# A change to a kernel

A Trainium2 kernel in raw Bass. Each change is traced through the code before it is run; then its result is given, and at the end why.

## The inputs

From the reference program:

~~~python
D_MODEL = 1024
BATCH = 1
SEQ = 512
DEPTH = 2
CHUNK = 64
Q_BLOCK = 128
A_HEADS = 8
A_HEAD_DIM = 64
A_WIDTH = A_HEADS * A_HEAD_DIM
IDX_HEADS = 8
IDX_DIM = 64
TOPK_MAX = 256
B_HEADS = 8
B_Q_LORA = 384
B_KV_LORA = 256
B_NOPE = 64
B_ROPE = 32
B_QK = B_NOPE + B_ROPE
B_V = 64
B_WIDTH = B_HEADS * B_V
ROPE_BASE = 10000.0
REL_BUCKETS = 32
REL_MAX_DIST = 128
D_FF = 2816
CONV_W = 3
EPS = 1e-6
IN_SIZES = (A_WIDTH, A_WIDTH, A_WIDTH,
            IDX_HEADS * IDX_DIM, IDX_DIM, IDX_HEADS,
            B_Q_LORA, B_KV_LORA, B_ROPE,
            D_MODEL, D_MODEL)
IN_COLS = 3 * A_WIDTH + IDX_HEADS * IDX_DIM + IDX_DIM + IDX_HEADS + B_Q_LORA + B_KV_LORA + B_ROPE + 2 * D_MODEL
DEPTH_2 = 1
HEAD_DIM = 64
DIL_PATTERNS = ((128, 1), (512, 4), (2048, 16))
DIL_BLOCK = 128
B_KV_HEADS = 2
B_GROUP = B_HEADS // B_KV_HEADS
CMP_LEN = 32
CMP_STRIDE = 16
CMP_HIDDEN = 128
SEL_BLOCK = 64
SEL_TOPN = 16
SEL_Q_CHUNK = 64
CMP_OVERLAP = (1.0, 2.0, 2.0, 2.0, 1.0)
WIN_LEN = 512
def setup_inputs(seed=0):
    out = dict(first_inputs(seed))
    for name, value in second_inputs(seed + 1).items():
        if name != "x":
            out[name + "_2"] = value
    return out
def setup_inputs(seed=0):
    import zlib
    import numpy as np
    out = dict(_drawn_inputs(seed))
    spreads = {}
    factors = {'rel_bias': 4.186,
     'norm_mix': 2.941,
     'a_q_norm': 8.0,
     'a_k_norm': 8.0,
     'b_cq_norm': 8.0,
     'b_ckv_norm': 8.0,
     'b_q_norm': 8.0,
     'b_k_norm': 8.0,
     'b_gate': 8.0,
     'conv_b': 4.359,
     'norm1_g_2': 8.0,
     'rel_bias_2': 5.532,
     'cmp_k_b1_2': 23.528,
     'cmp_v_b1_2': 64.0,
     'norm2_g_2': 4.819,
     'norm_f_g_2': 7.439}
    for name, (base, spread) in spreads.items():
        noise = np.random.default_rng([zlib.crc32(name.encode()), seed]).standard_normal(out[name].shape)
        drawn = base * np.exp(spread * noise) if base else spread * noise
        out[name] = jnp.asarray(drawn.astype(out[name].dtype))
    for name, factor in factors.items():
        out[name] = (out[name] * factor).astype(out[name].dtype)
    return out
~~~

## The kernel

This version passes the check below. Parts that the changes do not touch are left out, as marked.

~~~python
from contextlib import ExitStack
import numpy as np
import concourse.bass as bass
from concourse import mybir
F32 = mybir.dt.float32
F32R = mybir.dt.float32r
ALU = mybir.AluOpType
ACT = mybir.ActivationFunctionType
P = 128
S = 512
D = 1024
DC = D // P
LAYERS = 2
HEADS = 8
HD = 64
TOPK = 128
QL, KVL = 384, 256
QLC, KVLC = QL // P, KVL // P
# ... lines 19 to 21 left out
QB = S // P
# ... lines 23 to 29 left out
WT = 8
RING = 4
SPLIT = 2
HALVES = ((0, 12), (12, 10))
ARENA = 62
WIN = 2 * P * 2 + P
# ... lines 36 to 61 left out
C_EPS = C_VALID + 1
C_PERM = C_EPS + 1
C_COS = C_PERM + P
# ... lines 65 to 72 stand in the diff
W2_TILES = sum(W2_BLOCKS.values()) // WT
assert W1_TILES % RING == 0 and W2_TILES % RING == 0
INDEX = [(b, h) for b in range(1, QB) for h in range(HEADS)]
# ... lines 76 to 86 left out
SPREADS_A = [(k, c) for c in range(4) for k in ("qa", "ka")]
SPREADS = ["cq", "ckv"] + SPREADS_B + SPREADS_A
SPREAD_AT = {k: n for n, k in enumerate(SPREADS)}
# ... lines 90 to 105 stand in the diff
        t += [(("down", part, j), "v") for j in range(DC)]
    return t
# ... lines 108 to 122 left out
LAG_TURN, LAG_PV, SLOTS, PROBS = 3, 4, 4, 8
# ... lines 124 to 134 left out
MIX, FFN = 0, 1
# ... lines 136 to 138 left out
        self.square_added = sem("square_added")
# ... lines 140 to 155 left out
        count = {"v": 0, "a": 0}
# ... lines 157 to 160 left out
        self.tiles = len(tiles)
        self.count = count
        self.turns = len(items)
        self.pairs = len(items) // 2
        self.groups = len([0 for n in range(self.pairs) if closes(items[2 * n])])
        self.tile_done = sem(name + "tile_done")
        self.taken = {"v": sem(name + "tile_taken_v"), "a": sem(name + "tile_taken_a")}
# ... lines 168 to 174 left out
        self.pv_taken = sem(name + "pv_taken")
    def tile_no(self, key):
        return self.index[key]
    def wait_done(self, eng, L, key):
        eng.wait_ge(self.tile_done, L * self.tiles + self.index[key] + 1)
    def wait_taken(self, eng, L, key):
        who, c = self.release[self.index[key]]
        eng.wait_ge(self.taken[who], L * self.count[who] + c)
def cols(ap, first, n=1):
    return ap[:, first:first + n]
def two_blocks_kernel(nc, x_t, stream, par1, par2, consts, rows32, rows8, tables, spread, out_t, rows, scratch):
    with ExitStack() as ctx:
        def sb(name, shape, dt=F32):
            return ctx.enter_context(nc.sbuf_tensor(name, shape, dt))
        def sem(name):
            return ctx.enter_context(nc.semaphore(name))
        ring = sb("weight_ring", [P, RING, WT * P])
# ... lines 192 to 194 left out
        cst = sb("cst", [P, C_N])
# ... lines 196 to 198 left out
        sq = sb("sq", [P, 3, S])
# ... lines 200 to 202 left out
        newton = sb("newton", [P, S])
        work = sb("work", [P, 6, S])
        small = sb("small", [P, 128])
        tab = sb("tab", [32, 3 * HEADS])
        ident_r = sb("ident_r", [P, P], F32R)
        with nc.sbuf_tensor("arena", [P, ARENA, S], F32) as arena:
            pass
        arena_r = sb("arena_r", [P, ARENA, S], F32R)
        psum = [ctx.enter_context(nc.psum_tensor(f"out_tile{i}", [P, S], F32)) for i in range(4)]
        turn = [ctx.enter_context(nc.psum_tensor(f"turned{i}", [P, S], F32)) for i in range(2)]
        stat = [ctx.enter_context(nc.psum_tensor(f"stat{i}", [P, S], F32)) for i in range(2)]
        def chunks(first, n):
            return arena[:, first:first + n, :]
        def parts(hi, lo, step=1):
            def at(k, cols=slice(0, S), rows=slice(0, P)):
                return arena_r[rows, hi(k) if callable(hi) else hi + k * step, cols], \
                    arena_r[rows, lo(k) if callable(lo) else lo + k * step, cols]
            return at
        qa, ka, va, vb = chunks(0, 4), chunks(4, 4), chunks(8, 4), chunks(12, 4)
        h_mix = parts(24, 54)
        qn, qr, kn, kr = chunks(16, 4), chunks(20, 2), chunks(32, 4), chunks(22, 2)
        turned1 = chunks(54, 2 * SLOTS)
        strips = chunks(24, 8)
        qi, ki = chunks(32, 4), chunks(36, 1)
        misc, kr_all = chunks(37, 1), chunks(38, 1)
        rows_hi = arena_r[:, 39, :]
        cq, ckv = parts(40, 43), parts(46, 48)
# ... lines 230 to 233 left out
        mix_rstd = chunks(53, 1)
        y_a = parts(4, 0)
        y_b = parts(16, 32)
        h_ffn = parts(36, 44)
        merged = parts(8, 54)
        hid = (0, 12)
        aq, ak, av, bq = chunks(0, 4), chunks(4, 4), chunks(8, 4), chunks(12, 4)
        kc, vc = parts(32, 34), parts(36, 38)
        gelu = parts(40, 42)
        k_cmp, v_cmp = chunks(44, 1), chunks(45, 1)
        gates = arena[:, 46, 0:QB * 24].rearrange("p (b n) -> p b n", n=24)
# ... lines 245 to 251 stand in the diff
        bias_parts = ((stat[1], 0, HEADS, 0, 0, S), (psum[2], 0, 2 * HEADS, HEADS, WIN, S),
                      (psum[3], 0, HEADS, 0, S, WIN - S), (psum[3], WIN - S, 2 * HEADS, HEADS, WIN + S, WIN - S))
        ident = cols(cst, C_ID, P)
# ... lines 255 to 257 left out
        eps = cols(cst, C_EPS)
        wi = small[:, 0:32].rearrange("p (b h) -> p b h", h=HEADS)
        negmax, rsum, rinv = small[:, 32:40], small[:, 40:48], small[:, 48:56]
        top8 = small[:, 56:64]
        A = Section(sem, "one_", LAYERS, plan_first(), ITEMS_1)
        B = Section(sem, "two_", 1, plan_second(), ITEMS_2)
        norms = Norms(sem)
        landed = [sem(f"weights_landed{i}") for i in range(RING)]
        weights_begun = sem("weights_begun")
# ... lines 267 to 299 left out
        scaled = sem("scaled")
        load_first = sem("load_first")
        weights_hi = sem("weights_hi")
        weights_split = sem("weights_split")
# ... lines 304 to 323 left out
        def plain(eng):
            eng.sem_inc(waited, 1)
        @block.sync
        def _(sp):
            total = LAYERS * W1_TILES + W2_TILES
# ... lines 329 to 336 stand in the diff
                for s in range(RING):
                    sp.wait_ge(weights_split, i * RING + (s - RING + 1))
                    sp.dma_start(ring[:, s, :], stream[i * RING + s]).then_inc(landed[s], 16)
            for s in range(RING):
                sp.wait_ge(landed[s], 16 * (total // RING))
            for c in range(DC):
                sp.wait_ge(out_ready, c + 1)
                sp.dma_start(out_t[:, c, :], arena[:, c, :]).then_inc(out_done, 16)
            sp.wait_ge(out_done, 16 * DC)
        @block.tensor
        def _(pe):
            state = {"block": 0, "begin": False}
# ... lines 349 to 355 left out
            def stage(sec, L, tiles, base):
                def weight(i=None, per=0, wide=1):
                    b = state["block"]
                    state["block"] += wide
                    n, at = b // WT, slice(b % WT * P, (b % WT + wide) * P)
                    if b % WT == 0:
                        value = L * tiles + (base + n + 1)
                        if i is not None:
                            value = value + i * per
                        pe.wait_ge(weights_split, value)
                        state["begin"] = True
                    return w_hi[:, n % SPLIT, at], w_lo[:, n % SPLIT, at]
# ... lines 368 to 373 left out
                def linear(key, rhs, nk, m=P, ready=None, signal=h_ready):
                    ps = bank(key)
                    for k in range(nk):
                        w = weight()
                        if ready is not None:
                            pe.wait_ge(signal, ready + (k + 1))
                        ins = matmul(ps[0:m, :], (w[0][:, 0:m], w[1][:, 0:m]), rhs(k), start=(k == 0), stop=(k == nk - 1))
                    ins.then_inc(sec.tile_done, 1)
                def linear_pair(keys, rhs, nk, ready=None, signal=h_ready, beside={}, used=False):
                    banks = [bank(key) for key in keys]
                    for k in range(nk):
                        if k in beside:
                            beside[k]()
                        for ps in banks:
                            w = weight()
                            if ready is not None and ps is banks[0]:
                                pe.wait_ge(signal, ready + (k + 1))
                            ins = matmul(ps[:, :], w, rhs(k), start=(k == 0), stop=(k == nk - 1))
                            if k == nk - 1:
                                ins.then_inc(sec.tile_done, 1)
                        if used and k < nk - 1:
                            ins.then_inc(h_used, 1)
# ... lines 396 to 452 left out
                def attention(score, values, turned, keys, beside={}):
                    items, group = sec.items, 0
                    for i in range(sec.pairs + LAG_PV):
# ... lines 456 to 471 left out
                        if i >= LAG_PV:
                            m = i - LAG_PV
                            pair = items[2 * m:2 * m + 2]
                            _, _, b = pair[0]
# ... lines 476 to 487 left out
                            group += closes(pair[0])
                def linear_tiles(key, rhs, nk, ready=None, signal=None):
                    linear_pair((key(0), key(1)), rhs, nk, ready=ready, signal=signal)
# ... lines 491 to 496 stand in the diff
                pe.matmul(bank[0:rows_n, to:to + width], tab[:, table:table + rows_n], onehot[:, at:at + width],
                          start=True, stop=True).then_inc(rows_done, 1)
            with pe.Fori(0, LAYERS) as L:
                state["block"] = 0
                weight, bank, lines, token_major, norm_sum, attention, linear_tiles, sums = stage(A, L, W1_TILES, 0)
                linear, linear_pair = lines
# ... lines 503 to 509 left out
                ps = bank(("wi",))
                A.wait_taken(pe, L, ("misc",))
                plain(pe)
# ... lines 513 to 518 stand in the diff
                    if key == ("ckv", 0):
                        latent_sums("cq", QLC, 0)
                    for q in index_batch(n):
                        b, h = INDEX[q]
                        r = slice(h % 2 * HD, h % 2 * HD + HD)
                        pe.matmul(bank(("idx", b, h))[:, 0:(b + 1) * P], qi[r, h // 2, b * P:(b + 1) * P],
                                  ki[r, 0, 0:(b + 1) * P], start=True, stop=True).then_inc(A.tile_done, 1)
# ... lines 526 to 572 left out
                token_major("va", h_mix, DC, beside={1: last_keys, 2: spread_b(4), 3: spread_b(5), 5: spread_a(0),
                                                     6: spread_a(1), 7: spread_a(2)})
# ... lines 575 to 580 stand in the diff
                def values_over():
                    A.wait_taken(pe, L, ("vb", QB - 1))
                    plain(pe)
                def score1(banks, pair):
# ... lines 585 to 605 left out
                    if (h, b) == (0, 1):
                        pe.wait_ge(selected, L * (QB - 1) + QB - 1)
                        plain(pe)
                    for e in range(2):
                        pe.matmul(banks[e][:, keys], ident_r[:, :], sel_r[:, b - 1, keys], start=False, stop=True)\
                          .then_inc(A.tile_done, 1)
                def values1(item, k):
# ... lines 613 to 629 stand in the diff
                    v0, at = A.release[n0][1], state["block"]
                    if part == 0:
                        linear_pair((("up", 0), ("up", 1)), h_ffn, DC, ready=L * 5 * DC + 3 * DC,
# ... lines 633 to 635 left out
                    with pe.Fori(1 - part, n // 2) as i:
                        for s in (0, 2):
                            pe.wait_ge(A.taken["v"], L * A.count["v"] + i * 4 + (v0 + s - 3))
                            for k in range(DC):
                                for e in range(2):
# ... lines 641 to 643 left out
                                    if k == DC - 1:
# ... lines 645 to 657 stand in the diff
            linear, linear_pair = lines
            linear_pair((("aq", 0), ("aq", 1)), h_mix, DC, ready=LAYERS * 5 * DC,
# ... lines 660 to 716 left out
            def values2(item, k):
# ... lines 718 to 722 left out
                    return v_cmp[0:NCMP, 0, g * HD:(g + 1) * HD]
# ... lines 724 to 732 stand in the diff
                pe.wait_ge(B.taken["v"], v0)
# ... lines 734 to 750 left out
                linear_tiles(lambda j: ("down", part, j), parts(*hid), n, LAYERS * FC + first, hid_done)
            norm_sum(LAYERS + 1, MIX)
        @block.scalar
        def _(act):
# ... lines 755 to 763 left out
            def load_strips(dst, t, signal):
                act.wait_ge(rows_out, 16 * (t + 1))
                row = P * (WIN - 1)
# ... lines 767 to 773 left out
            def raw_upper(base, k, gain, dst):
# ... lines 775 to 779 left out
                act.activation(turn[k % 2][:, :], x[:, k, :], ACT.Identity, scale=gain(k)).then_inc(raw_done, 1)
            def root(L, which):
                norms.wait_summed(act, L, which)
# ... lines 783 to 788 stand in the diff
                    act.wait_ge(row_used, L * len(SQUARES) + n - SQUARE_SLOTS + 1)
                act.activation(row_slot(key), src, ACT.Square, scale=WIDTHS[key[0]] ** -0.5).then_inc(row_square, 1)
            def row_root_of(L, norm, rows=P):
                n = ROW_NORMS.index(norm)
                act.wait_ge(row_used, L * len(SQUARES) + SQUARE_AT[dict(lat=("ckv", 1), qk=("ka", 3), b=("kn", 3))[norm]] + 1)
# ... lines 794 to 810 left out
            def take(sec, L, key, dst, rows=P):
                act.activation(dst, psum[sec.tile_no(key) % 4][0:rows, :], ACT.Copy).then_inc(sec.taken["a"], 1)
# ... lines 813 to 842 left out
            with act.Fori(0, LAYERS) as L:
                def take_tile(key, dst, rows=P):
                    A.wait_done(act, L, key)
                    take(A, L, key, dst, rows)
                def square_and_take(key, dst):
                    A.wait_done(act, L, key)
                    row_square_of(L, key, psum[A.tile_no(key) % 4][:, :])
# ... lines 850 to 861 stand in the diff
                    m = ("cq", "ckv").index(name)
                    for k in range(n):
                        count = L * (QLC + KVLC) + m * QLC + k + 1
                        act.wait_ge(latent_raw, count)
# ... lines 866 to 882 left out
                    act.activation(qr[:, r, :], psum[A.tile_no(("uqr", r)) % 4][:, :], ACT.Copy).then_inc(rope_raw, 1)
# ... lines 884 to 890 left out
                for c in range(4):
                    square_and_take(("kn", c), kn[:, c, :])
                row_root_of(L, "b")
# ... lines 894 to 905 stand in the diff
                        A.wait_done(act, L, (name, j))
# ... lines 907 to 909 left out
                        act.activation(work[:, 2 * (j % 2) + g, :], psum[A.tile_no((name, j)) % 4][:, :], ACT.Sigmoid,
                                       bias=p1[:, bass.ds(c, 1)]).then_inc(A.taken["a"], 1)
                for k in range(DC):
                    A.wait_taken(act, L, ("out", k))
# ... lines 914 to 921 stand in the diff
                    with act.Fori(0, n // 2) as i:
                        for s in range(4):
                            act.wait_ge(A.tile_done, L * A.tiles + i * 4 + (n0 + s + 1))
                            c = L * PC_N + i * 16 + (PC_CONV + 8 * first + 4 * s)
                            act.activation(work[:, s, :], psum[(n0 + s) % 4][:, :], ACT.Identity,
                                           scale=p1[:, bass.ds(c + 2, 1)], bias=p1[:, bass.ds(c + 3, 1)])\
# ... lines 928 to 946 left out
            act.activation(k_cmp[:, 0, 0:64], psum[B.tile_no(("kcmp",)) % 4][:, 0:64], ACT.Copy)\
               .then_inc(B.taken["a"], 1)
            B.wait_done(act, 0, ("vcmp",))
            act.activation(v_cmp[0:NCMP, 0, 0:P], psum[B.tile_no(("vcmp",)) % 4][0:NCMP, 0:P], ACT.Copy)\
               .then_inc(B.taken["a"], 1)
            B.wait_taken(act, 0, ("vcmp",))
# ... lines 953 to 958 stand in the diff
            for k in range(DC):
                B.wait_taken(act, 0, ("out", k))
# ... lines 961 to 969 stand in the diff
                    for s in (0, 2):
                        act.wait_ge(B.tile_done, i * 4 + (n0 + s + 1))
                        act.activation(work[:, s, :], psum[(n0 + s) % 4][:, :], ACT.Silu).then_inc(B.taken["a"], 1)
                    act.wait_ge(hid_done, i * 2 + (LAYERS * FC + first + 2))
            for k in range(DC):
                B.wait_taken(act, 0, ("down", 1, k))
# ... lines 976 to 978 left out
        def _(dve):
            def took(ins, sec):
                ins.then_inc(sec.taken["v"], 1)
            def tile(sec, L, key):
                sec.wait_done(dve, L, key)
                return psum[sec.tile_no(key) % 4]
# ... lines 985 to 1012 left out
            def spread_wait(L, key):
                n = SPREAD_AT[key]
                dve.wait_ge(spread_done, L * len(SPREADS) + n + 1)
                return turn[n % 2][:, :]
            def apply_rows(L, key, dst, src, gain):
# ... lines 1018 to 1029 stand in the diff
                dve.wait_ge(raw_done, count + (k + 1))
                plain(dve)
                dve.tensor_tensor(lo, turn[k % 2][:, :], hi.bitcast(F32), ALU.subtract).then_inc(h_ready, 1)
            def residual(sec, L, key, norm=None, raw=None):
                for j in range(DC + 1):
                    if j < DC:
                        took(dve.tensor_tensor(x[:, j, :], tile(sec, L, key(j))[:, :], x[:, j, :], ALU.add), sec)
                    if raw and j >= 1:
# ... lines 1038 to 1043 stand in the diff
                    plain(dve)
                    dve.tensor_tensor(ps, ps, scale, ALU.mult).then_inc(scaled, 1)
# ... lines 1046 to 1060 left out
            def attention(sec, L, bias, width, gate, target, beside):
                items, group = sec.items, 0
                for i in range(sec.pairs + LAG_PV):
# ... lines 1064 to 1073 left out
                    if 1 <= i <= sec.pairs:
# ... lines 1075 to 1080 left out
                        if kind == "cmp" and b == 0:
                            dve.drain()
                            ins = dve.tensor_tensor(rinv[:, c:c + 2], rinv[:, c:c + 2],
# ... lines 1084 to 1088 left out
                        scale = gate(items[n])
                        dve.tensor_scalar(part, part, column, scale, ALU.mult,
                                          ALU.bypass if scale is None else ALU.mult).then_inc(sec.prob_odd, 1)
                    if i >= LAG_PV and closes(items[2 * (i - LAG_PV)]):
                        m = i - LAG_PV
                        kind, h, _ = items[2 * m]
                        dve.wait_ge(sec.pv_done, L * sec.pairs + m + 1)
                        split(stat[group % 2][:, :], target(kind, h // 2)).then_inc(sec.pv_taken, 1)
                        group += 1
            def p1col(L, c, rows=P):
# ... lines 1099 to 1105 stand in the diff
                                         in1=rowmask[0:rows_n, at:at + width], op0=ALU.mult, op1=ALU.add)\
                   .then_inc(rows_ready, 1)
# ... lines 1108 to 1121 left out
                dve.tensor_tensor(pos[:, 1, :, twice], p2[:, P2_POS:P2_POS + 16], pos[:, 0, :, twice].bitcast(F32),
                                  ALU.subtract)
# ... lines 1124 to 1130 stand in the diff
                def add_index(n):
                    for q in index_batch(n):
                        b, h = INDEX[q]
                        w = (b + 1) * P
                        total, rel = sel[:, b - 1, 0:w], psum[A.tile_no(("idx", b, h)) % 4][:, 0:w]
# ... lines 1136 to 1162 left out
                def latent_input(name, n, column, dst):
                    m, factor = ("cq", "ckv").index(name), spread_wait(L, name)
                    for k in range(n + 1):
                        if k < n:
# ... lines 1167 to 1169 left out
                            ins = dve.scalar_tensor_tensor(out=latent_bank(name, k), in0=chunk, scalar=p1col(L, column + k),
# ... lines 1171 to 1175 left out
                        if k >= 1:
                            hi, lo = dst(k - 1)
                            dve.wait_ge(latent_hi, L * (QLC + KVLC) + m * QLC + k)
                            ins = dve.tensor_tensor(lo, latent_bank(name, k - 1), hi.bitcast(F32), ALU.subtract)
# ... lines 1180 to 1236 left out
                    took(dve.tensor_tensor(work[:, 5, :], tile(A, L, ("pb", j))[:, :], work[:, 2 * (j % 2) + 1, :],
                                           ALU.mult), A)
                    A.wait_taken(dve, L, ("ga", j))
                    took(dve.tensor_tensor(work[:, 4, :], tile(A, L, ("pa", j))[:, :], work[:, 2 * (j % 2), :],
                                           ALU.mult), A)
# ... lines 1242 to 1251 left out
                    n0 = A.tile_no(("up", 2 * first))
# ... lines 1253 to 1279 left out
                    ps = tile(B, 0, ("aq", c))[:, :]
# ... lines 1281 to 1287 left out
            for name, buf in (("kc", kc), ("vc", vc)):
                for g in range(2):
# ... lines 1290 to 1299 left out
                    for n, (p, h, q) in enumerate(zip(places[1], places[0], sources)):
                        ins = dve.tensor_tensor(p, q, h.bitcast(F32), ALU.subtract)
# ... lines 1302 to 1329 left out
                took(dve.tensor_scalar(aq[:, c, :], tile(B, 0, ("aq", c))[:, :], -HD ** -0.5, None, ALU.mult), B)
            for c in range(4):
                took(dve.tensor_copy(ak[:, c, :], tile(B, 0, ("ak", c))[:, :]), B)
            for b in range(QB):
                took(dve.tensor_copy(av[:, b, :], tile(B, 0, ("av", b))[:, :]), B)
            for c in range(4):
                took(dve.tensor_scalar(bq[:, c, :], tile(B, 0, ("bq", c))[:, :], -HD ** -0.5, None, ALU.mult), B)
# ... lines 1337 to 1347 left out
            def strips_landed(i):
                if i == 0:
                    dve.wait_ge(strips_branch_in, 16)
                if B.items[2 * min(i, B.pairs - 1)][0] == "A":
# ... lines 1352 to 1358 stand in the diff
                       lambda kept: scale_pair(B, 0, (("gate", 0), ("upp", 0)), kept))
            for part, (first, n) in enumerate(HALVES):
                n0 = B.tile_no(("gate", first))
                a0 = B.release[n0][1] - 1
                with dve.Fori(0, n // 2) as i:
                    for s in (1, 3):
                        dve.wait_ge(B.tile_done, i * 4 + (n0 + s + 1))
# ... lines 1366 to 1373 left out
            for k in range(DC):
                dve.scalar_tensor_tensor(out=arena[:, k, :], in0=x[:, k, :], scalar=cols(p2, P2_NF + k),
                                         in1=last, op0=ALU.mult, op1=ALU.mult)\
# ... lines 1377 to 1396 stand in the diff
                plain(pool)
                part = prob(n, NCMP if kind == "cmp" else (b + 1) * P)
# ... lines 1399 to 1411 stand in the diff
                pool.memset(maskb[:, :], 0.0).then_inc(maskb_ready, 1)
# ... lines 1413 to 1438 stand in the diff
                    normalise(B, 0, n, None)
                    continue
                if (kind, h, b) == ("cmp", 0, 0):
                    pool.wait_ge(gates_ready, 1)
                    plain(pool)
# ... lines 1444 to 1454 stand in the diff
    nf = np.maximum(n, 1).astype(np.float32)
    large = exact + (np.log(nf / exact) / np.float32(np.log(128 / exact)) * (nb - exact)).astype(np.int32)
# ... lines 1457 to 1505 left out
def _blocks(w, order="col", width=P):
    k = w.shape[0] // P
    n = -(-w.shape[1] // width)
    out = np.zeros((n, k, P, P), w.dtype)
    for j in range(n):
        part = w[:, j * width:(j + 1) * width]
        out[j, :, :, :part.shape[1]] = part.reshape(k, P, part.shape[1])
    if order == "row":
        out = out.transpose(1, 0, 2, 3)
    return out.reshape(n * k, P, P)
def _paired(blocks, k):
    first = blocks[:2 * k].reshape(2, k, P, P).transpose(1, 0, 2, 3).reshape(-1, P, P)
    return np.concatenate([first, blocks[2 * k:]])
def _merge(pa, pb, ga, gb):
    out = []
# ... lines 1521 to 1527 stand in the diff
    for at, n in HALVES:
# ... lines 1529 to 1533 left out
    return np.concatenate([w, w], axis=1)
def _columns(v):
    return v.reshape(-1, P).T
def _stream(a):
    parts = []
    for l in range(LAYERS):
        z = a["w_in"][l]
        sizes = (512, 512, 512, 512, 64, 8, QL, KVL, ROPE, D, D)
        qa, ka, va, qi, ki, wi, cq, ckv, kr, ga, gb = np.split(z, np.cumsum(sizes)[:-1], axis=1)
# ... lines 1543 to 1546 left out
        parts += [_blocks(uq[:, :, HD:].reshape(QL, -1)), _blocks(uq[:, :, :HD].reshape(QL, -1))]
# ... lines 1548 to 1557 stand in the diff
    def groups(w):
        return np.concatenate([_blocks(_twice(w[:, g * HD:(g + 1) * HD])) for g in range(2)])
    w2k, w2v = a["cmp_k_w2_2"][0], a["cmp_v_w2_2"][0]
# ... lines 1561 to 1567 stand in the diff
    assert b.shape[0] == WT * (LAYERS * W1_TILES + W2_TILES)
    return np.ascontiguousarray(b.reshape(-1, WT, P, P).transpose(0, 2, 1, 3)).reshape(-1, P, WT * P)
def _parameters(a):
    p = np.zeros((P, LAYERS, PC_N), np.float32)
    for l in range(LAYERS):
# ... lines 1573 to 1578 left out
        for gain, plain, turned in ((a["b_q_norm"][l], PC_BQ, PC_BQR), (a["b_k_norm"][l], PC_BK, PC_BKR)):
            q[:, plain], q[:, turned] = np.tile(gain[:HD], 2), np.tile(gain[HD:], 4)
# ... lines 1581 to 1590 left out
def kernel(**inputs):
# ... lines 1592 to 1595 left out
    consts, rows32, rows8 = _constants()
# ... lines 1597 to 1612 left out
    rows = nc.dram_tensor("bias_kept", (3 * HEADS, WIN), F32, kind="Internal").ap()
# ... lines 1614 to 1617 left out
~~~

## The check

Each version is built for the chip and then run in the instruction-level simulator with its race detector on. The run must end, and the outputs must be finite and agree with the reference within bounds. A version can fail by a data race, a semaphore race, a deadlock, NaN or inf, wrong values, a read of memory that it has not written, or a refusal by the build. The simulator fills memory that was never written with NaN and refuses most reads of bytes that still belong to an earlier tile.

## Change 1, to the kernel above

~~~diff
--- before.py
+++ after.py
@@ -65,8 +65,8 @@
 C_SIN = C_COS + S
 C_CMP = C_SIN + S
 C_N = C_CMP + QB * 32
-W1_BLOCKS = dict(qi=32, misc=8, ki=8, cq=24, ckv=16, qa=32, uqr=6, uqn=12, kn=8, fill=6, ka=32, va=32, vb=8, merge=192,
-                 out=64, up=352, down=176, pad=16)
+W1_BLOCKS = dict(qi=32, misc=8, ki=8, cq=24, ckv=16, qa=32, uqr=6, uqn=12, kn=8, fill=6, ka=32, va=32, vb=8, pad=16, merge=192,
+                 out=64, up=352, down=176)
 W1_TILES = sum(W1_BLOCKS.values()) // WT
 W2_BLOCKS = dict(aq0=16, kc=16, vc=16, w1=32, w2=2, padw=6, ksl=16, kw=16, v2=32, aq=16, ak=32, av=32, bq=32, out=64,
                  up=352, down=176, pad=8)
@@ -90,16 +90,18 @@
 def index_batch(n):
     return range(sum(INDEX_COUNT[:n]), sum(INDEX_COUNT[:n + 1]))
 def plan_first():
-    t = [(("qi", c), "a") for c in range(4)] + [(("misc",), "a"), (("ki",), "a"), (("wi",), "v")]
+    t = [(("qi", c), "v" if c < 2 else "a") for c in range(4)] + [(("misc",), "a"), (("ki",), "a"), (("wi",), "v")]
     for n, key in enumerate(BESIDE_INDEX):
         t += [(key, "a")] + [(("idx",) + INDEX[q], "v") for q in index_batch(n)]
     t += [(("krr",), "v"), (("krp",), "v")] + [(("uqr", r), "v") for r in range(2)]
     t += [(("qn", 0), "a")] + [(("qp", r), "v") for r in range(2)] + [(("qn", c), "a") for c in range(1, 4)]
     t += [(("kn", c), "a") for c in range(4)] + [(("ka", c), "a") for c in range(4)]
     t += [(("va", b), "a") for b in range(QB)] + [(("vb", b), "a") for b in range(QB)]
+    t += [(("none", n), "a") for n in range(2)]
     t += attention_tiles(ITEMS_1)
     for j in range(DC):
-        t += [(("pb", j), "v"), (("pa", j), "v"), (("gb", j), "a"), (("ga", j), "a")]
+        projections, gates = [(("pb", j), "v"), (("pa", j), "v")], [(("gb", j), "a"), (("ga", j), "a")]
+        t += gates + projections if j else projections + gates
     t += [(("out", j), "v") for j in range(DC)]
     for part, (first, n) in enumerate(HALVES):
         t += [(("up", j), "v") for j in range(2 * first, 2 * (first + n))]
@@ -245,7 +247,7 @@
         ksl, kw, v2 = chunks(47, 2), chunks(49, 2), chunks(51, 2)
         turned2 = chunks(16, 2 * SLOTS)
         strips_b = chunks(32, 8)
-        y_2 = parts(lambda k: 4 + k if k < 4 else 8 + k, lambda k: k if k < 4 else 50 + k)
+        y_2 = parts(lambda k: 12 + k if k < 4 else k, lambda k: 54 + k if k < 4 else k - 4)
         onehot = arena[0:32, 44:47, :].rearrange("p a b -> p (a b)")
         rowmask = arena[0:2 * HEADS, 47:50, :].rearrange("p a b -> p (a b)")
         biasrow = arena[0:2 * HEADS, 0:3, :].rearrange("p a b -> p (a b)")
@@ -329,8 +331,10 @@
             for i in range(XPARTS):
                 part = slice(i * DC // XPARTS, (i + 1) * DC // XPARTS)
                 sp.dma_start(x[:, part, :], x_t[:, part, :]).then_inc(load_x[i], 16)
-            sp.dma_start(cst[:, 0:C_COS], consts[:, 0:C_COS]).then_inc(load_first, 16)
-            for s in range(RING):
+                if i == 1:
+                    sp.dma_start(cst[:, 0:C_COS], consts[:, 0:C_COS]).then_inc(load_first, 16)
+                    sp.dma_start(ring[:, 0, :], stream[0]).then_inc(landed[0], 16)
+            for s in range(1, RING):
                 sp.dma_start(ring[:, s, :], stream[s]).then_inc(landed[s], 16)
             sp.dma_start(cst[:, C_COS:C_N], consts[:, C_COS:C_N]).then_inc(load_cst, 16)
             with sp.Fori(1, total // RING) as i:
@@ -491,6 +495,7 @@
                     for j in range(2, DC):
                         linear(key(j), rhs, nk)
                 return weight, bank, (linear, linear_pair), token_major, norm_sum, attention, linear_tiles, row_sums()
+            pe.nop().then_inc(weights_begun, 1)
             pe.wait_ge(load_first, 16)
             pe.wait_ge(load_small, 16 * NSMALL)
             for bank, to, rows_n, table, at, width in bias_parts:
@@ -513,6 +518,7 @@
                 for b in range(QB):
                     ins = pe.transpose(ps[:, b * 32:(b + 1) * 32], misc[0:32, 0, b * P:(b + 1) * P], ident[0:32, 0:32])
                 ins.then_inc(A.tile_done, 1)
+                A.wait_taken(pe, L, ("qi", 1))
                 A.wait_taken(pe, L, ("ki",))
                 for n, key in enumerate(BESIDE_INDEX):
                     linear(key, h_mix, DC)
@@ -575,6 +581,14 @@
                 token_major("vb", ckv, KVLC, beside={1: spread_a(3)})
                 pe.wait_ge(spread_taken, L * len(SPREADS) + 2 + len(SPREADS_B))
                 plain(pe)
+                def pads_over():
+                    A.wait_done(pe, L, ("vb", QB - 1))
+                    for _ in range(W1_BLOCKS["pad"] // WT):
+                        weight(wide=WT)
+                        state["begin"] = False
+                        pe.nop().then_inc(weights_begun, 1)
+                    for _ in range(2):
+                        pe.nop().then_inc(A.tile_done, 1)
                 def spreads_over():
                     pe.wait_ge(spread_taken, L * len(SPREADS) + len(SPREADS))
                     plain(pe)
@@ -613,17 +627,15 @@
                     kind, h, b = item
                     return (va if kind == "a" else vb)[:, k, h * HD:(h + 1) * HD]
                 attention(score1, values1, turned1, lambda item: (item[2] + 1, P),
-                          {LAG_TURN: spreads_over, LAG_PV: values_over})
-                pe.wait_ge(A.pv_taken, L * A.groups + A.groups)
-                plain(pe)
-                for j in range(DC):
+                          {0: pads_over, LAG_TURN: spreads_over, LAG_PV: values_over})
+                linear(("pb", 0), y_b, 4, ready=L * A.groups, signal=A.pv_taken)
+                linear(("pa", 0), y_a, 4, ready=L * A.groups + 4, signal=A.pv_taken)
+                linear_pair((("gb", 0), ("ga", 0)), h_ffn, DC, ready=L * 5 * DC + 2 * DC)
+                for j in range(1, DC):
+                    linear(("gb", j), h_ffn, DC)
+                    linear(("ga", j), h_ffn, DC)
                     linear(("pb", j), y_b, 4)
                     linear(("pa", j), y_a, 4)
-                    if j == 0:
-                        linear_pair((("gb", j), ("ga", j)), h_ffn, DC, ready=L * 5 * DC + 2 * DC)
-                    else:
-                        linear(("gb", j), h_ffn, DC)
-                        linear(("ga", j), h_ffn, DC)
                 linear_tiles(lambda j: ("out", j), merged, DC, L * DC, merged_done)
                 for part, (first, n) in enumerate(HALVES):
                     n0 = A.tile_no(("up", 2 * first))
@@ -645,13 +657,9 @@
                                         ins.then_inc(A.tile_done, 1)
                     state["block"] = at + 2 * n * DC
                     linear_tiles(lambda j: ("down", part, j), parts(*hid), n, L * FC + first, hid_done)
-                A.wait_done(pe, L, ("down", 1, DC - 1))
-                for _ in range(W1_BLOCKS["pad"] // WT):
-                    weight(wide=WT)
-                    state["begin"] = False
-                    pe.nop().then_inc(weights_begun, 1)
+                assert A.tiles % 4 == 0, A.tiles
                 pe.wait_ge(A.taken["a"], L * A.count["a"] + A.count["a"])
-                pe.wait_ge(A.taken["v"], L * A.count["v"] + A.count["v"])
+                pe.wait_ge(A.taken["v"], L * A.count["v"] + A.count["v"] - 2)
                 pe.wait_ge(A.turn_taken, L * A.turns + A.turns)
             state["block"] = 0
             weight, bank, lines, token_major, norm_sum, attention, linear_tiles, _ = stage(B, 0, 0, LAYERS * W1_TILES)
@@ -724,9 +732,7 @@
                 c = k % 2 * 256 + (kind == "win") * P + g * HD
                 return v2[:, k // 2, c:c + HD]
             attention(score2, values2, turned2, lambda item: (1, NCMP) if item[0] == "cmp" else (item[2] + 1, P))
-            pe.wait_ge(B.pv_taken, B.groups)
-            plain(pe)
-            linear_tiles(lambda j: ("out", j), y_2, DC)
+            linear_tiles(lambda j: ("out", j), y_2, DC, 0, B.pv_taken)
             for part, (first, n) in enumerate(HALVES):
                 n0 = B.tile_no(("gate", first))
                 v0, a0, at = B.release[n0 + 1][1] - 1, B.release[n0][1] - 1, state["block"]
@@ -783,6 +789,8 @@
                 act.activation(rstd[:, :], stat[which % 2][:, :], ACT.Abs_reciprocal_sqrt, scale=1.0 / D, bias=eps)
                 act.drain()
                 act.activation(newton[:, :], rstd[:, :], ACT.Square).then_inc(norms.root_ready, 1)
+            def load_table(function):
+                act.activation(small[:, 100:101], eps, function)
             def row_square_of(L, key, src):
                 n = SQUARE_AT[key]
                 if n >= SQUARE_SLOTS:
@@ -850,12 +858,8 @@
                     take(A, L, key, dst)
                 root(L, MIX)
                 norm_upper(L * 3 * DC, h_mix, L * 2 * (DC - 1), lambda: A.wait_done(act, L, ("qi", 1)))
-                for c in range(4):
-                    if c < 2:
-                        act.wait_ge(scaled, L * 4 + c + 1)
-                        take(A, L, ("qi", c), qi[:, c, :])
-                    else:
-                        take_tile(("qi", c), qi[:, c, :])
+                for c in range(2, 4):
+                    take_tile(("qi", c), qi[:, c, :])
                 take_tile(("misc",), misc[0:96, 0, :], 96)
                 take_tile(("ki",), ki[:, 0, :])
                 def latent_upper(name, n, dst):
@@ -894,12 +898,18 @@
                 for c in range(4):
                     square_and_take(("ka", c), ka[:, c, :])
                 row_root_of(L, "qk")
+                load_table(ACT.Exp)
                 for b in range(QB):
                     take_tile(("va", b), va[:, b, :])
                 load_strips(strips, 0, strips_in)
                 for b in range(QB):
                     take_tile(("vb", b), vb[:, b, :])
+                A.wait_done(act, L, ("none", 1))
+                plain(act)
+                for _ in range(2):
+                    act.sem_inc(A.taken["a"], 1)
                 attention(A, L, turned1, lambda item: (item[2] + 1) * P)
+                load_table(ACT.Sigmoid)
                 norm_upper(L * 3 * DC + DC, h_ffn)
                 for j in range(DC):
                     for g, name in ((1, "gb"), (0, "ga")):
@@ -914,8 +924,9 @@
                     raw_upper(L * 5 * DC + 3 * DC, k, lambda k: p1col(L, PC_FFN + k), h_ffn)
                     square(L, FFN, k)
                 root(L, FFN)
+                load_table(ACT.Silu)
                 norm_upper(L * 3 * DC + 2 * DC, h_ffn, L * 2 * (DC - 1) + DC - 1, lambda: A.wait_done(act, L, ("up", 1)))
-                act.wait_ge(scaled, L * 4 + 4)
+                act.wait_ge(scaled, L * 2 + 2)
                 for part, (first, n) in enumerate(HALVES):
                     n0 = A.tile_no(("up", 2 * first))
                     v0 = A.release[n0][1]
@@ -953,6 +964,7 @@
             load_strips(strips_b, 2, strips_branch_in)
             B.wait_taken(act, 0, ("v2", QB - 1))
             act.activation(arena[:, 46, 0:QB * 24], arena[:, 46, 0:QB * 24], ACT.Sigmoid).then_inc(gates_ready, 1)
+            load_table(ACT.Exp)
             B.wait_done(act, 0, ("bq", 3))
             load_strips(strips, 1, strips_last_in)
             attention(B, 0, turned2, lambda item: NCMP if item[0] == "cmp" else (item[2] + 1) * P)
@@ -961,9 +973,10 @@
                 raw_upper(LAYERS * 5 * DC + 2 * DC, k, lambda k: cols(p2, P2_N2 + k), h_ffn)
                 square(LAYERS, FFN, k)
             root(LAYERS, FFN)
+            load_table(ACT.Silu)
             norm_upper(LAYERS * 3 * DC + DC, h_ffn, LAYERS * 2 * (DC - 1) + DC - 1,
                        lambda: B.wait_done(act, 0, ("upp", 0)))
-            act.wait_ge(scaled, LAYERS * 4 + 2)
+            act.wait_ge(scaled, LAYERS * 2 + 2)
             for part, (first, n) in enumerate(HALVES):
                 n0 = B.tile_no(("gate", first))
                 with act.Fori(0, n // 2) as i:
@@ -1018,12 +1031,13 @@
                 factor = spread_wait(L, key)
                 dve.scalar_tensor_tensor(out=dst, in0=src, scalar=gain, in1=factor, op0=ALU.mult, op1=ALU.mult)\
                    .then_inc(spread_taken, 1)
-            def add_square(L, which, k):
+            def add_square(L, which, k, total=None):
                 if k < 1 or k == DC - 1:
                     return
                 norms.wait_square(dve, L, which, k)
-                dve.tensor_tensor(newton[:, :], sq[:, 0, :] if k == 1 else newton[:, :], sq[:, k % 3, :], ALU.add)\
-                   .then_inc(norms.square_added, 1)
+                total = stat[1 - which][:, :] if total is None else total
+                dve.tensor_tensor(newton[:, :] if k == DC - 2 else total, sq[:, 0, :] if k == 1 else total,
+                                  sq[:, k % 3, :], ALU.add).then_inc(norms.square_added, 1)
                 dve.drain()
             def raw_lower(count, k, dst):
                 hi, lo = dst(k)
@@ -1038,6 +1052,9 @@
                         raw_lower(raw[0], j - 1, raw[1])
                     if norm and j >= 1:
                         add_square(norm[0], norm[1], j - 1)
+            def scale_index_queries(L, scale):
+                for c in range(2):
+                    took(dve.tensor_tensor(qi[:, c, :], tile(A, L, ("qi", c))[:, :], scale, ALU.mult), A)
             def scale_pair(sec, L, keys, scale):
                 for key in keys:
                     ps = tile(sec, L, key)[:, :]
@@ -1099,7 +1116,7 @@
                 return p1[0:rows, bass.ds(L * PC_N + c, 1)]
             for k in range(DC):
                 raw_lower(0, k, h_mix)
-                add_square(0, MIX, k)
+                add_square(0, MIX, k, newton[:, :])
             dve.wait_ge(rows_done, len(bias_parts))
             for bank, to, rows_n, table, at, width in bias_parts:
                 dve.scalar_tensor_tensor(out=biasrow[0:rows_n, at:at + width], in0=bank[0:rows_n, to:to + width], scalar=-1.0,
@@ -1124,7 +1141,7 @@
             with dve.Fori(0, LAYERS) as L:
                 scale = inverse_root(L, MIX)
                 norm_input(L * 3 * DC, lambda k: p1col(L, PC_MIX + k), scale, h_mix,
-                           lambda kept: scale_pair(A, L, (("qi", 0), ("qi", 1)), kept), mix_rstd[:, 0, :])
+                           lambda kept: scale_index_queries(L, kept), mix_rstd[:, 0, :])
                 weights = tile(A, L, ("wi",))[:, 0:QB * 32].rearrange("p (b h) -> p b h", h=32)[:, :, 0:HEADS]
                 took(dve.tensor_scalar(wi, weights, HEADS ** -0.5 * HD ** -0.5, None, ALU.mult), A)
                 dve.drain()
@@ -1352,7 +1369,7 @@
                     dve.wait_ge(strips_last_in, 16)
             dve.wait_ge(gates_ready, 1)
             attention(B, 0, bias2, lambda item: NCMP if item[0] == "cmp" else (item[2] + 1) * P, gate2,
-                      lambda kind, c: y_2(c + (0 if kind == "A" else 4)), strips_landed)
+                      lambda kind, c: y_2(c + (4 if kind == "A" else 0)), strips_landed)
             residual(B, 0, lambda j: ("out", j), (LAYERS, FFN), (LAYERS * 2 * DC + DC, h_ffn))
             scale = inverse_root(LAYERS, FFN)
             norm_input(LAYERS * 3 * DC + DC, lambda k: cols(p2, P2_N2 + k), scale, h_ffn,
@@ -1377,20 +1394,23 @@
                    .then_inc(out_ready, 1)
         @block.gpsimd
         def _(pool):
-            def split_tile(number, s, arrived, reused):
+            def split_upper(number, s, arrived):
                 pool.wait_ge(landed[s], arrived)
-                if reused:
-                    pool.wait_ge(weights_begun, number)
+                pool.wait_ge(weights_begun, number + 1)
                 plain(pool)
                 pool.tensor_tensor(w_hi[:, s % SPLIT, :].rearrange("p (w c) -> p w c", c=P),
                                    ring[:, s, :].rearrange("p (w c) -> p w c", c=P),
                                    ones.unsqueeze(1).to_broadcast([P, WT, P]), ALU.mult).then_inc(weights_hi, 1)
+            def split_lower(number, s):
                 pool.wait_ge(weights_hi, number + 1)
                 pool.tensor_tensor(w_lo[:, s % SPLIT, :], ring[:, s, :], w_hi[:, s % SPLIT, :].bitcast(F32),
                                    ALU.subtract).then_inc(weights_split, 1)
-            def group(number, turn, reused=True):
+            def split_tile(number, s, arrived):
+                split_upper(number, s, arrived)
+                split_lower(number, s)
+            def group(number, turn):
                 for s in range(RING):
-                    split_tile(number + s, s, turn * 16 + 16, reused or s > 0)
+                    split_tile(number + s, s, turn * 16 + 16)
             def normalise(sec, L, n, gate):
                 kind, h, b = sec.items[n]
                 pool.wait_ge(sec.inverse_ready, L * sec.pairs + n // 2 + 1)
@@ -1399,13 +1419,14 @@
                 pool.tensor_scalar(part, part, rinv[:, n % 8:n % 8 + 1], 1.0 if gate is None else gate, ALU.mult,
                                    ALU.mult).then_inc(sec.prob_even, 1)
             before = -(-sum(W1_BLOCKS[k] for k in ("qi", "misc", "ki", "cq", "ckv", "qa", "ka", "va", "uqr", "uqn", "kn", "fill", "vb")) // WT)
-            early = before // RING * RING
+            pads = W1_BLOCKS["pad"] // WT
+            early, go_on = before // RING * RING, before + pads
+            assert go_on % RING == RING - SPLIT
             pool.wait_ge(load_first, 16)
             with pool.Fori(0, LAYERS) as L:
-                def tile_of_group(s):
-                    split_tile(L * W1_TILES + (early + s), s, (L * (W1_TILES // RING) + early // RING) * 16 + 16, True)
-                group(L * W1_TILES, L * (W1_TILES // RING), reused=False)
-                with pool.Fori(1, early // RING) as i:
+                def place(n):
+                    return L * W1_TILES + n, n % RING, (L * (W1_TILES // RING) + n // RING) * 16 + 16
+                with pool.Fori(0, early // RING) as i:
                     group(L * W1_TILES + i * RING, L * (W1_TILES // RING) + i)
                 A.wait_done(pool, L, ("qn", 3))
                 plain(pool)
@@ -1413,26 +1434,31 @@
                 pool.wait_ge(maskb_ready, L * 2 + 1)
                 plain(pool)
                 pool.memset(maskb[0:64, S - 64:S], BIG).then_inc(maskb_ready, 1)
-                for s in range(before - early + 1):
-                    tile_of_group(s)
+                for n in range(early, before):
+                    split_tile(*place(n))
+                for n in range(before, go_on):
+                    pool.wait_ge(landed[n % RING], place(n)[2])
+                    pool.sem_inc(weights_hi, 1)
+                    pool.sem_inc(weights_split, 1)
                 for n in range(0, A.turns, 2):
-                    if n == A.turns // 4:
+                    if n in (8, 24):
+                        split_upper(*place(go_on + n // 24))
+                    if n in (16, 40):
+                        split_lower(*place(go_on + n // 24)[0:2])
+                    if n == A.turns // 4 + 2:
                         pool.wait_ge(strips_in, L * 16 + 16)
                         plain(pool)
                         pool.memset(strips[0:64, :, S - 64:S], BIG).then_inc(strips_ready, 1)
                     normalise(A, L, n, None)
-                for s in range(before - early + 1, RING):
-                    tile_of_group(s)
-                with pool.Fori(early // RING + 1, W1_TILES // RING) as i:
+                with pool.Fori((go_on + SPLIT) // RING, W1_TILES // RING) as i:
                     group(L * W1_TILES + i * RING, L * (W1_TILES // RING) + i)
-                pool.wait_ge(weights_begun, L * W1_TILES + W1_TILES)
             first, last = LAYERS * W1_TILES, LAYERS * W1_TILES + W2_TILES - W2_BLOCKS["pad"] // WT
             ready = first + sum(W2_BLOCKS[k] for k in ("aq0", "kc", "vc", "w1", "w2", "padw", "ksl", "kw", "v2", "aq", "ak", "av",
                                                        "bq")) // WT + 1
             with pool.Fori(first // RING, ready // RING) as i:
                 group(i * RING, i)
             for n in range(ready // RING * RING, ready):
-                split_tile(n, n % RING, 16 * (n // RING + 1), True)
+                split_tile(n, n % RING, 16 * (n // RING + 1))
             for n in range(0, B.turns, 2):
                 kind, h, b = B.items[n]
                 if kind == "A":
@@ -1444,11 +1470,11 @@
                 at = 3 * h + ("cmp", "sel", "win").index(kind)
                 normalise(B, 0, n, gates[:, b, at:at + 1])
             for n in range(ready, -(-ready // RING) * RING):
-                split_tile(n, n % RING, 16 * (n // RING + 1), True)
+                split_tile(n, n % RING, 16 * (n // RING + 1))
             with pool.Fori(-(-ready // RING), last // RING) as i:
                 group(i * RING, i)
             for n in range(last // RING * RING, last):
-                split_tile(n, n % RING, 16 * (n // RING + 1), True)
+                split_tile(n, n % RING, 16 * (n // RING + 1))
 def _bucket_one(rel):
     nb, exact = 16, 8
     n = np.abs(rel)
@@ -1521,7 +1547,7 @@
     for j in range(DC):
         pa_j, pb_j, ga_j, gb_j = (b.reshape(DC, -1, P, P)[j] for b in (pa, pb, ga, gb))
         gates = np.concatenate([gb_j, ga_j])
-        out += [pb_j, pa_j, _paired(gates, DC) if j == 0 else gates]
+        out += [pb_j, pa_j, _paired(gates, DC)] if j == 0 else [gates, pb_j, pa_j]
     return np.concatenate(out)
 def _ffn(first, second, down):
     out = []
@@ -1548,10 +1574,10 @@
         ukv = a["b_w_ukv"][l].reshape(KVL, HEADS, 2, HD)
         parts += [_blocks(ukv[:, :, 0].reshape(KVL, -1)), np.zeros((W1_BLOCKS["fill"], P, P), z.dtype)]
         parts += [_blocks(ka), _blocks(va, "row"), _blocks(ukv[:, :, 1].reshape(KVL, -1), "row")]
+        parts += [np.zeros((W1_BLOCKS["pad"], P, P), z.dtype)]
         parts += [_merge(_blocks(a["w_proj_a"][l]), _blocks(a["w_proj_b"][l]), _blocks(ga), _blocks(gb))]
         up = a["w_up"][l]
         parts += [_paired(_blocks(a["w_out"][l]), DC)] + _ffn(up[:, :FF], up[:, FF:], a["w_down"][l])
-        parts += [np.zeros((W1_BLOCKS["pad"], P, P), z.dtype)]
     z = a["w_in_2"][0]
     sizes = (512, 512, 512, 512, 128, 128, 128, 128, 128, 128, 24)
     aq, ak, av, bq, kc, vc, ksl, vsl, kw, vw, gl = np.split(z, np.cumsum(sizes)[:-1], axis=1)
@@ -1561,7 +1587,7 @@
     parts += [_paired(_blocks(aq[:, :2 * P]), DC), _paired(groups(kc), DC), groups(vc), a["cmp_k_w1_2"][0].reshape(16, P, P), a["cmp_v_w1_2"][0].reshape(16, P, P)]
     parts += [_twice(w2k)[None], _twice(w2v)[None], np.zeros((W2_BLOCKS["padw"], P, P), z.dtype)]
     parts += [groups(ksl), groups(kw), _blocks(np.concatenate([vsl, vw, gl, np.zeros((D, P), z.dtype)], axis=1), "row")]
-    parts += [_blocks(aq[:, 2 * P:]), _blocks(ak), _blocks(av, "row"), _blocks(bq), _paired(_blocks(a["w_out_2"][0]), DC)]
+    parts += [_blocks(aq[:, 2 * P:]), _blocks(ak), _blocks(av, "row"), _blocks(bq), _paired(_blocks(np.roll(a["w_out_2"][0], -D // 2, axis=0)), DC)]
     parts += _ffn(a["w_gate_2"][0], a["w_up_2"][0], a["w_down_2"][0])
     parts += [np.zeros((W2_BLOCKS["pad"], P, P), z.dtype)]
     b = np.concatenate(parts)
~~~

### Trace

**Step 1. The hunks in order.**
- `W1_BLOCKS`: `pad=16` moves from the end to between `vb` and `merge`.
- `plan_first`: qi 0 and 1 go to "v"; two `none` tiles are added; gates precede projections for j ≥ 1.
- `y_2`: the two halves of its index swap.
- Sync: the `cst` load and ring slot 0 move into the x loop, at i == 1.
- PE: a starting `nop` on `weights_begun`; a wait on qi 1; `pads_over`; attention hooks; the merge order; waits on `pv_taken`; the pad loop leaves the tail; the tail wait on "v" drops by 2.
- ACT: `load_table` into `small[:, 100:101]`; qi 0 and 1 no longer taken; increments for `none`; `scaled` thresholds of 2 per layer.
- DVE: squares accumulate in `stat[1 - which]`; `scale_index_queries`; the target index swaps.
- Pool: `split_upper`/`split_lower`, `number + 1`, pads passed over by `sem_inc`, two splits placed inside attention.
- Host: merge order, pad position, `np.roll` of `w_out_2`.

**Step 2. Sizes.** Blocks before the pad: 32+8+8+24+16+32+6+12+8+6+32+32+8 = 224, which is 28 tiles. Pads are 16 blocks, so tiles 28 and 29. The rest is 192+64+352+176 = 784 blocks. The total is 1024 blocks, or 128 tiles, a multiple of `RING` = 4. In Pool, `before` = 28, `early` = 28, `pads` = 2, `go_on` = 30, and 30 % 4 = 2 = `RING - SPLIT`. The assertion holds, and `_stream` puts its zeros in the matching place.

**Step 3. Does the initial nop with `number + 1` keep the old reuse rule?** The old rule let tile N be split at `weights_begun` ≥ N, so tile N−1 had begun and tile N−2, its slot partner for `SPLIT` = 2, was over. The count is now one higher and the threshold is N+1, so the meaning is the same. Tile 0 asks for 1, given by `pe.nop().then_inc(weights_begun, 1)`. Tile 1 asks for 2, given when tile 0 begins. Tile 128, first of layer 1, asks for 129, given when tile 127 begins. The removed end-of-layer wait is covered by this.

**Step 4. Pads on the Pool side.** For n = 28 and 29 Pool waits for `landed`, then does `sem_inc` on `weights_hi` and `weights_split`. Could the sequencer increment pass tile 27's lower split? Between them stands the `maskb_ready` wait on a memset queued after that split, and the Trainium skill's PSUM page calls the GpSimd queue strict FIFO. After this, both semaphores stand at 30. Sync refills slot 0 at 29 and slot 1 at 30, after the landing waits. That order holds.

**Step 5. Pads on the PE side.** `pads_over` runs at key 0 of attention. It waits for `("vb", QB - 1)`, then for `weights_split` 29 and 30, each followed by a nop on `weights_begun`. The printed lines give one increment per tile: the old layer end waited for exactly `W1_TILES` of them, the pad nops included. In layer 0 the count is 1 + 28 + 2 = 31 after `pads_over`.

**Step 6. Splits inside attention: can each be met?** The lines are `if n in (8, 24): split_upper(*place(go_on + n // 24))`.
- n = 8: 8 // 24 = 0, tile 30. `split_upper` waits for `weights_begun` ≥ 31. The count is 31, so it goes on.
- n = 16: `split_lower` of tile 30; `weights_hi` ≥ 31 is met, `weights_split` becomes 31.
- n = 24: 24 // 24 = 1, tile 31. `split_upper` waits for `weights_begun` ≥ 32.

Who gives the 32nd increment? It belongs to the beginning of tile 30. Tile 30 is the first of `merge`, and its first `weight()` call is in `linear(("pb", 0), y_b, 4, ...)`, which PE issues after `attention(score1, ...)` returns. The hooks are `{0: pads_over, LAG_TURN: spreads_over, LAG_PV: values_over}`; of these only `pads_over` touches `weights_begun`, and it is already counted.

**Step 7. Can PE finish attention without Pool's item 24?** The wait comes before `normalise(A, L, n, None)` in the same pass, on Pool's own stream. So items 24, 26, … are not normalised and `prob_even` stops at 12 increments. The PE lines that turn the probabilities are left out, but the even items get their 1/sum from Pool alone, so PE's turn of pair 12 has to wait for it. DVE's target split waits for `sec.pv_done` and so stops too. Even if the PE ran ahead, `pb 0` waits for `ready=L * A.groups` plus increments of `A.pv_taken`, which need every group closed. The loop is: Pool at `weights_begun` 32, PE at the turn of pair 12, no one left to begin tile 30.

**Step 8. Is the premise of one increment per tile open to doubt?** The matmul helper is left out. The old kernel supports it: it split just `before - early + 1` = 1 tile ahead of attention and left 29, 30 and 31 until after, which is what this count allows. The second block likewise splits only one tile past `bq`. The slot for tile 31 is in fact free, as tile 29 is a pad, but the semaphore does not say so.

**Step 9. Remaining places.**
- `y_2`: kind A gets k = 4..7 with hi k and lo k−4, the same chunks as before; the roll by −512 brings old rows 0..511 to k = 4..7. It agrees.
- Merge: `[gates, pb_j, pa_j]` matches PE's gb, ga, pb, pa, and the pair for j = 0 is last in both.
- `scaled`: one `scale_pair` per layer gives 2; the second block then waits `LAYERS * 2 + 2`. It agrees.
- `add_square`: one PSUM input (`total`) beside one from SBUF, fp32 out, legal; the sum returns to `newton` at k = 6. Who else uses `stat[1 - which]` then is partly left out.
- qi 0 and 1: DVE writes `qi`; PE now waits for qi 1 on "v" before the index matmuls.
- `load_table` writes column 100 of `small`, beyond the printed uses up to 64.
- `none`: two nops and two `sem_inc` on ACT, after `wait_done`, keep the counts level.

**Step 10. Weighing.** The stop at n = 24 in layer 0 depends on no schedule: the threshold is 32 and the count cannot pass 31 before attention ends. Any doubt over `stat` banks is only possible and partly unseen. The forecast is a deadlock, during the first layer's attention.

Verdict before the run: it deadlocks (chance of passing: 9 in 100).

### Result

The version failed with a semaphore race.

~~~text
SemaphoreRace: PE (I-1489) waits for semaphore $102 one_tile_taken_a >= 32, which can be met by Activation (I-8424) (incremented it to 30), Activation (I-8428) (incremented it to 31), Activation (I-8432) (incremented it to 32) and also by Activation (I-8424) (incremented it to 30), Activation (I-8441) (incremented it to 34), Activation (I-8442) (incremented it to 35): on hardware the wait may pass after either.
~~~

## Trying a fix

The tiles released on "a" up to `ka` number 25; `va` brings 29, `vb` 33, `none` 35. So PE's wait for 32 means `vb` 2, likely for the first attention tile, four tiles later. The message lets 34 and 35, the two `act.sem_inc` lines for `none`, replace 31 and 32. ACT waits only for `none` 1 to be done, which PE signals after `vb` 3 is computed, not copied out. Those sequencer increments are ordered neither after the wait nor after the `vb` copies. The repair must put them behind `vb` 3's taking; an ACT wait there does so and keeps the counts. The race may hide steps 6 and 7: tile 31 asks for 32 begun where 31 exist. Its slot's last reader was tile 27, so 31 is enough.

~~~diff
--- before.py
+++ after.py
@@ -906,4 +906,5 @@
                     take_tile(("vb", b), vb[:, b, :])
                 A.wait_done(act, L, ("none", 1))
+                A.wait_taken(act, L, ("vb", QB - 1))
                 plain(act)
                 for _ in range(2):
@@ -1395,7 +1396,7 @@
         @block.gpsimd
         def _(pool):
-            def split_upper(number, s, arrived):
+            def split_upper(number, s, arrived, ahead=0):
                 pool.wait_ge(landed[s], arrived)
-                pool.wait_ge(weights_begun, number + 1)
+                pool.wait_ge(weights_begun, number + (1 - ahead))
                 plain(pool)
                 pool.tensor_tensor(w_hi[:, s % SPLIT, :].rearrange("p (w c) -> p w c", c=P),
@@ -1443,5 +1444,5 @@
                 for n in range(0, A.turns, 2):
                     if n in (8, 24):
-                        split_upper(*place(go_on + n // 24))
+                        split_upper(*place(go_on + n // 24), n // 24)
                     if n in (16, 40):
                         split_lower(*place(go_on + n // 24)[0:2])
~~~

ACT's wait for 33 puts both `none` increments behind all four `vb` copies; PE's nops do not depend on it, so it adds no cycle. Tile 31 now waits for 31 begun, given by the second pad's nop after `vb` 3 is done, hence after tile 27's last read of that slot. All totals stay. The remaining risk is a further fault hidden behind the race, chiefly in the `stat` banks or the merge waits, whose other users are partly left out. Chance of passing: 68 in 100.

The patched version passed the check.

The run confirms that the two edits together pass; the patched version was not run on a chip. The ACT wait cures the race: both `none` increments now follow the `vb` copies. The lower `weights_begun` threshold for tile 31 was not tested alone, so the deadlock of steps 6 and 7 is read from the code, part of which is left out. The pads and both early splits stay; ACT gives up only issuing those increments before its copies end. PE's `pads_over` could hold the wait instead, before its nops on `A.tile_done`; that was not run.

## Why change 1 failed

The rule that decides the case is on the Trainium skill's PSUM page: the sequencer waits for earlier instructions to be dispatched, not completed. A copy raises the semaphore on completion; a bare `sem_inc` is sequencer work.

The kernel before had no `none` tiles. Every visible "a" increment there rode on an activation, in FIFO order.

A chip could be harmed (not run): PE could write the bank while ACT reads it, which the PSUM page describes as a collision with wrong data.

The trace in hindsight. Step 9 went wrong: "two nops and two `sem_inc` on ACT, after `wait_done`, keep the counts level." It checked only that the totals agree, and not which event each increment stands for. `plain(act)` gives no order either, being itself only a `sem_inc` on `waited`. Step 4 had asked exactly this question for Pool's `sem_inc` and found the `maskb_ready` wait; it was never asked for ACT.

Step 10 therefore forecast the wrong failure: by the tile counts the race lies at the start of attention, before Pool's item 24.

Step 7 is wrong that `pb 0` needs every group closed: its own waits end at `L * A.groups + 4`, and those of `pa 0` go on to `L * A.groups + 8`. PE still issues both after attention, so the loop does not rest on that sentence.

No run showed the deadlock of steps 6 and 7: the first check stopped at the race, and the patched version removes both faults at once. Its arithmetic holds if each begun tile raises `weights_begun` once; the helper that does so, and PE's waits in the turns, are left out. Step 8 already saw that tile 31's slot partner, 29, is a pad, which is why the lower threshold is sound.

To carry over. When a bare `sem_inc` joins a semaphore that other instructions raise on completion, check for each wait that does not count it that it is ordered after the increments which that wait counts, or after the wait itself; a matching total does not show it.
